# A change to a kernel

A Trainium2 kernel in Tile for eight cores. Each change is traced through the code before it is run; then its result is given, and at the end why.

## The inputs

From the reference program:

~~~python
D_MODEL = 1024
BATCH = 1
SEQ = 1024
DEPTH = 1
SSD_D_INNER = 1024
SSD_HEAD_DIM = 64
SSD_HEADS = SSD_D_INNER // SSD_HEAD_DIM
SSD_GROUPS = 2
SSD_D_STATE = 128
SSD_CONV = 4
SSD_CHUNK = 128
SSD_CONV_DIM = SSD_D_INNER + 2 * SSD_GROUPS * SSD_D_STATE
SSD_NORM_EPS = 1e-5
DA_HEADS = 8
DA_HEAD_DIM = 64
DA_WIDTH = DA_HEADS * 2 * DA_HEAD_DIM
ROPE_THETA = 500000.0
ROPE_DIM = DA_HEAD_DIM // 4
Q_BLOCK = 128
SUBLN_EPS = 1e-5
D_FF = 2816
FFN_CONV = 3
N_BRANCH = 2
NORM_EPS = 1e-6
IN_SPLITS = (
    SSD_D_INNER,
    SSD_D_INNER + SSD_CONV_DIM,
    SSD_D_INNER + SSD_CONV_DIM + SSD_HEADS,
    SSD_D_INNER + SSD_CONV_DIM + SSD_HEADS + DA_WIDTH,
    SSD_D_INNER + SSD_CONV_DIM + SSD_HEADS + 2 * DA_WIDTH,
    SSD_D_INNER + SSD_CONV_DIM + SSD_HEADS + 3 * DA_WIDTH,
)
IN_WIDTH = SSD_D_INNER + SSD_CONV_DIM + SSD_HEADS + 3 * DA_WIDTH + N_BRANCH * D_MODEL
kernel_name = 'hybrid_ssd_diffattn_gated_convffn'
~~~

The reference program's inputs, by name, type and shape, before any split over the cores:

~~~text
x: bfloat16 [1, 1024, 1024]
c: bfloat16 [1, 1024]
w_ada: bfloat16 [1, 1024, 6144]
b_ada: bfloat16 [1, 6144]
pre_norm1_w: bfloat16 [1, 1024]
w_in: bfloat16 [1, 1024, 7696]
conv_ssd_w: bfloat16 [1, 4, 1536]
conv_ssd_b: bfloat16 [1, 1536]
dt_bias: bfloat16 [1, 16]
a_log: bfloat16 [1, 16]
d_skip: bfloat16 [1, 16]
ssd_norm_w: bfloat16 [1, 1024]
w_ssd_o: bfloat16 [1, 1024, 1024]
lambda_q1: bfloat16 [1, 64]
lambda_k1: bfloat16 [1, 64]
lambda_q2: bfloat16 [1, 64]
lambda_k2: bfloat16 [1, 64]
subln_w: bfloat16 [1, 128]
w_attn_o: bfloat16 [1, 1024, 1024]
w_out: bfloat16 [1, 1024, 1024]
post_norm1_w: bfloat16 [1, 1024]
pre_norm2_w: bfloat16 [1, 1024]
w_up: bfloat16 [1, 1024, 5632]
conv_ffn_w: bfloat16 [1, 3, 5632]
conv_ffn_b: bfloat16 [1, 5632]
w_down: bfloat16 [1, 2816, 1024]
post_norm2_w: bfloat16 [1, 1024]
~~~

## The kernel

This version passes the check below. Parts that the changes do not touch are left out, as marked.

~~~python
import numpy as np
import ml_dtypes
import concourse.bass as bass
import concourse.tile as tile
from concourse import mybir
AF = mybir.ActivationFunctionType
ALU = mybir.AluOpType
BF = mybir.dt.bfloat16
F32 = mybir.dt.float32
AX = mybir.AxisListType.X
ALL = [list(range(8))]
NEG = -1.0e30
def input_shard_spec():
    return {}
def _const_bf():
    p = np.arange(128)
    ident = np.eye(128)
    u = (p[:, None] <= p[None, :]).astype(np.float32)
    sl = (p[:, None] > p[None, :]).astype(np.float32)
    mq = np.where(p[None, :] > p[:, None], NEG, 0.0)
    mk = np.where(p[:, None] > p[None, :], NEG, 0.0)
    ones = np.ones((128, 128))
    return np.concatenate([ident, u, sl, mq, mk, ones], axis=1).astype(ml_dtypes.bfloat16)
# ... lines 24 to 38 left out
def kernel(tc, ins, outs):
    nc = tc.nc
    V, S, G, T, Y = nc.vector, nc.scalar, nc.gpsimd, nc.tensor, nc.sync
    out = outs[0]
    pid = nc.partition_id()
    def dep(inst, on):
        tc.add_manual_dep(
            inst.ins, on.ins.name,
            mybir.DependencyInfo(mybir.DependencyClass.Sync, mybir.DependencyReason.DATA),
            reason="stream")
    chain = []
    def stream(out_ap, in_ap, depth=3):
        i = Y.dma_start(out=out_ap, in_=in_ap)
        if len(chain) >= depth:
            dep(i, chain[-depth])
        chain.append(i)
        return i
    with tc.sbuf_pool(name="c", bufs=1) as cp, tc.sbuf_pool(name="w", bufs=1) as wp, \
            tc.sbuf_pool(name="t", bufs=2) as tp, tc.psum_pool(name="ps", bufs=3) as pp:
        def ps(shape, dt=F32, name="ps"):
            return pp.tile(shape, dt, tag="ps", name=name, bufs=3)
        def ps2(name="S"):
            return pp.tile([128, 1024], F32, tag="S", name=name, bufs=2)
        TAGS = {"qb": ("pT", 4), "qr": ("pT", 4), "b512": ("pT", 4), "jk5": ("jk", 2)}
        def tt(shape, dt, name, bufs=2):
            tag, bufs = TAGS.get(name, (name, bufs))
            return tp.tile(shape, dt, tag=tag, name=name, bufs=bufs)
        R2 = 54 * 1024
        PR = R2
        P2 = PR + 32 * 1024
        HR = P2 + 40 * 1024
        def at(shape, dt, name, off):
            return wp.tile(shape, dt, name=name, offset=off)
# ... lines 72 to 81 left out
        wout = at([128, 8, 1024], BF, "wout", 36 * 1024)
        slots = [4096 * i for i in range(9)] + [P2 + 4096 * i for i in range(10)] + [PR + 4096 * i for i in range(8)]
        slots += [36 * 1024 + 4096 * i for i in range(4)] + [0, 4096]
        wup = [at([128, 8, 256], BF, f"wup{i}", slots[i]) for i in range(22)]
        wdn = [at([128, 2, 1024], BF, f"wdn{i}", slots[22 + i]) for i in range(11)]
        og = at([128, 8, 1024], BF, "og", 16384)
        hTo = at([128, 8, 131], BF, "hTo", 43072)
        dgx = [at([128, 128], BF, f"dg{i}", 45184 + 256 * i) for i in range(7)] + [cp.tile([128, 128], BF, name="dg7")]
        gsend = at([128, 8, 2, 128], BF, "gsend", HR + 16448)
        fT = at([128, 22, 128], BF, "fT", HR + 16448)
        xr = at([128, 1027], BF, "xr", P2)
        xc = at([128, 1024], F32, "xc", P2 + 2080)
        xth = at([128, 1024], BF, "xth", P2 + 6176)
        bsend = at([128, 8, 3, 128], BF, "bsend", P2 + 8224)
        bcx = at([128, 4, 128], F32, "bcx", P2 + 14368)
        dec = at([128, 2, 8, 128], BF, "dec", P2)
        cbm = at([128, 8, 128], BF, "cbm", P2 + 4096)
        pvb = at([128, 8, 128], BF, "pvb", P2 + 6144)
        laU = at([128, 8, 2, 128], BF, "laU", P2 + 8224)
        xdt = at([128, 16, 64], BF, "xdt", P2 + 8192)
        xde = at([128, 16, 64], BF, "xde", P2 + 10240)
        eaT = at([128, 1024], BF, "eaT", P2 + 14336)
        B0 = P2 + 16416
        kT = at([128, 1024], BF, "kT", B0)
        qT = at([128, 1024], BF, "qT", B0 + 2048)
        cq = at([128, 2048], BF, "cq", B0 + 4096)
        va = at([128, 8, 128], BF, "va", B0 + 8192)
        brecv = at([128, 8, 3, 128], BF, "brecv", B0 + 10272)
        sz = at([128, 1024], BF, "sz", B0 + 16416)
        xsT = at([128, 1024], BF, "xsT", B0 + 18464)
        ysend = at([128, 8, 128], BF, "ysend", B0 + 20512)
        hT = at([128, 8, 1027], BF, "hT", HR)
        x1 = at([128, 1024], F32, "x1", HR)
        yn = at([128, 8, 128], BF, "yn", HR + 4096)
        ms_ = at([128, 8, 128], BF, "ms_", HR + 6144)
        mT = at([128, 8, 128], BF, "mT", HR + 8192)
        x1b = at([128, 1024], BF, "x1b", HR + 10240)
        hT2 = at([128, 8, 130], BF, "hT2", HR + 12288)
        x2 = at([128, 1024], BF, "x2", HR + 14368)
        w_ada = ins["w_ada"][0]
        w_in = ins["w_in"][0]
        w_up = ins["w_up"][0]
        xd_ = ins["x"][0]
        def kp(ap):
            return ap.rearrange("(k p) n -> p k n", p=128)
        def r128(v):
            return v.rearrange("(k p) -> k p", p=128)
        t1 = cp.tile([106, 128], BF, name="t1")
        S.dma_start(out=t1[0:8, :], in_=r128(ins["c"][0]))
        xo = cp.tile([128, 1024], BF, name="xo")
        stream(xo[:], xd_[bass.ds(pid * 128, 128), :])
        cb = cp.tile([128, 768], BF, name="cb")
        S.dma_start(out=cb[:], in_=nc.inline_tensor(_const_bf(), name="cbf")[:, :])
        IDN, U, SL, MQ, MK, ONE = [cb[:, 128 * i:128 * i + 128] for i in range(6)]
        S.dma_start(out=t1[16:24, :], in_=r128(ins["pre_norm2_w"][0]))
        S.dma_start(out=t1[8:16, :], in_=r128(ins["pre_norm1_w"][0]))
        S.dma_start(out=t1[24:72, :], in_=r128(ins["b_ada"][0]))
        stream(ada1[:], kp(w_ada[:, bass.ds(pid * 256, 256)]))
        for i in range(8):
# ... lines 141 to 143 left out
        pq_ = cp.tile([128, 128], BF, name="pq_")
# ... lines 145 to 155 left out
        def ld(w, n, depth=2):
            for q in range(4):
                stream(w[:, 2 * q:2 * q + 2, :], kp(ins[n][0][256 * q:256 * q + 256, :]), depth)
        def ld_up(i, depth=2):
            o = 256 * (i // 2) + 2816 * (i % 2)
            stream(wup[i][:], kp(w_up[:, o:o + 256]), depth)
        def ld_dn(i):
            stream(wdn[i][:], kp(ins["w_down"][0][256 * i:256 * i + 256, :]))
        ld(wso, "w_ssd_o")
        ld(wao, "w_attn_o")
        nhalf = cp.tile([128, 8], F32, name="nhalf")
        V.memset(nhalf[:], -0.5)
        def rsqrt(dst, src, scale, eps, name):
            n = src.shape[-1]
            tmp = tt([128, n], F32, "rs" + name)
            V.tensor_scalar(tmp[:], src, scale, eps, ALU.mult, ALU.add)
            G.tensor_tensor(dst, tmp[:], nhalf[:, 0:n], ALU.pow)
        pc = ps([128, 8], BF)
        T.transpose(pc[:], t1[0:8, :], IDN[0:8, 0:8])
        ct = cp.tile([128, 8], F32, name="ct")
        V.tensor_copy(ct[:], pc[:])
        cth = cp.tile([128, 8], F32, name="cth")
        S.activation(cth[:], ct[:], AF.Tanh, scale=0.5)
        csl = cp.tile([128, 8], BF, name="csl")
        V.scalar_tensor_tensor(csl[:], cth[:], 1.0, ct[:], ALU.add, ALU.mult)
        def modvec(wt, nb, name, extra=None):
            nt = nb + (extra is not None)
            ms = cp.tile([128, nt], F32, name="ms" + name)
# ... lines 184 to 190 left out
            mg = cp.tile([128, 8, nt], F32, name="mg" + name)
# ... lines 192 to 195 left out
        def own_scale(dst):
            ssx = cp.tile([128, 1], F32, name="ssx")
            jk = tt([128, 1024], BF, "jk")
            S.activation(jk[:], xo[:], AF.Square, accum_out=ssx[:])
            rsqrt(dst, ssx[:], 1.0 / 1024, 1e-6, "x")
# ... lines 201 to 203 left out
        PT0 = cp.tile([128, 72], F32, name="PT0")
        V.tensor_copy(PT0[:], pt0[:])
        wu = ps([128, 512])
        for _ in range(12):
            T.matmul(wu[:], lhsT=IDN, rhs=cb[:, 0:512], start=True, stop=True)
        V.memset(hT[:, :, 0:3], 0.0)
        sh1 = cp.tile([128, 8], F32, name="sh1")
        A1 = cp.tile([128, 8], F32, name="A1")
        for j in range(4):
            first_dg = V.tensor_scalar(dgx[j][:], IDN, m1[:, j, 2:3], None, ALU.mult)
        V.tensor_tensor(sh1[:].rearrange("p (r j) -> p r j", j=2), m1[:, 0:4, 0:2], PT0[:, 24:32].rearrange("p (r j) -> p r j", j=2), ALU.add)
        V.tensor_tensor(A1[:].rearrange("p (r j) -> p r j", j=2), m1[:, 4:8, 0:2], PT0[:, 32:40].rearrange("p (r j) -> p r j", j=2), ALU.add)
        V.scalar_tensor_tensor(A1[:], A1[:], 1.0, PT0[:, 8:16], ALU.add, ALU.mult)
        for j in range(4, 8):
            V.tensor_scalar(dgx[j][:], IDN, m1[:, j, 2:3], None, ALU.mult)
        for g in range(2):
            for k in range(8):
                if k % 4 == 0:
                    big = ps2()
                px = big[:, 512 * (k % 2):512 * (k % 2) + 512] if k % 4 < 2 else ps([128, 512])
                for i in range(4):
                    T.matmul(px[:, 128 * i:128 * i + 128], lhsT=xt[4 * g + i][:, 128 * k:128 * k + 128], rhs=dgx[4 * g + i][:], start=True, stop=True)
                dst = hT[:, k, 3 + 512 * g:3 + 512 * g + 512]
                if k % 2 == 0:
                    S.activation(dst, px[:, 0:512], AF.Identity, bias=sh1[:, k:k + 1], scale=A1[:, k:k + 1])
                else:
                    V.tensor_scalar(dst, px[:, 0:512], A1[:, k:k + 1], sh1[:, k:k + 1], ALU.mult, ALU.add)
        def rows(dst, src):
            dep(G.dma_start(out=dst, in_=src), first_dg)
        rows(t1[72:76, :], r128(ins["conv_ssd_b"][0, 1024:1536]))
        for j in range(4):
            rows(t1[76 + 4 * j:80 + 4 * j, :], r128(ins["conv_ssd_w"][0, j, 1024:1536]))
        rows(t1[92:93, :], ins["conv_ssd_b"][:, bass.ds(pid * 128, 128)])
        rows(t1[93:97, :], ins["conv_ssd_w"][0, :, bass.ds(pid * 128, 128)])
        rows(t1[97:105, :], r128(ins["ssd_norm_w"][0]))
        rows(t1[105:106, :], ins["subln_w"][:, :])
        lamv = cp.tile([128, 4, 64], BF, name="lamv")
        for j, n in enumerate(("lambda_q1", "lambda_k1", "lambda_q2", "lambda_k2")):
            rows(lamv[:, j, :], ins[n][0, :].partition_broadcast(128))
        dtv = cp.tile([128, 2, 2], BF, name="dtv")
        rows(dtv[:, 0, :], ins["dt_bias"][0, bass.ds(pid * 2, 2)].partition_broadcast(128))
        rows(dtv[:, 1, :], ins["a_log"][0, bass.ds(pid * 2, 2)].partition_broadcast(128))
        dsk = cp.tile([128, 1], BF, name="dsk")
        for h in range(2):
            rows(dsk[64 * h:64 * h + 64, :], ins["d_skip"][0, bass.ds(pid * 2 + h, 1)].partition_broadcast(64))
        pn_w = cp.tile([16, 128], BF, name="pn_w")
        rows(pn_w[0:8, :], r128(ins["post_norm1_w"][0]))
        rows(pn_w[8:16, :], r128(ins["post_norm2_w"][0]))
        t2 = cp.tile([88, 128], BF, name="t2")
        t3 = cp.tile([88, 128], BF, name="t3")
        for j in range(2):
            rows(t2[44 * j:44 * j + 44, :], r128(ins["conv_ffn_w"][0, j]))
        rows(t3[0:44, :], r128(ins["conv_ffn_w"][0, 2]))
        rows(t3[44:88, :], r128(ins["conv_ffn_b"][0]))
        pt = ps([128, 106], BF)
        T.transpose(pt[:], t1[:], IDN[0:106, 0:106])
        PT1 = cp.tile([128, 106], F32, name="PT1")
        V.tensor_copy(PT1[:], pt[:])
        hw = cp.tile([128, 25], F32, name="hw")
        V.tensor_scalar(hw[:], PT1[:, 72:97], 0.5, None, ALU.mult)
        def qk_proj(j, g):
            p_ = ps2()
            for k in range(8):
                T.matmul(p_[:, 0:512], lhsT=wqkv[:, k, 128 * j:128 * j + 128], rhs=hT[:, k, 3 + 512 * g:515 + 512 * g], start=k == 0, stop=k == 7)
            qb = tt([128, 512], BF, "qb")
            S.activation(qb[:], p_[:, 0:512], AF.Copy, scale=0.125 if j == 0 else 1.0)
            return qb
        def qk_rot(j, g, qb):
            dst = (qT, kT)[j]
            sl_ = slice(512 * g, 512 * g + 512)
            p2_ = ps([128, 512])
            T.matmul(p2_[:], lhsT=pq_[:], rhs=qb[:], start=True, stop=True)
            qr = tt([128, 512], BF, "qr")
            V.tensor_tensor(qr[:], p2_[:], cq[:, 1024 + 512 * g:1536 + 512 * g], ALU.mult)
            V.tensor_tensor(dst[:, sl_], qb[:], cq[:, sl_], ALU.mult)
            V.tensor_tensor(dst[:, sl_], dst[:, sl_], qr[:], ALU.add)
        dtr = cp.tile([128, 8, 2], F32, name="dtr")
        def v_tiles(i0, n):
            p_ = ps([128, 3, 130])
            for i in range(n):
                for k in range(8):
                    t0 = 3 + 128 * (i0 + i)
                    T.matmul(p_[:, i, :], lhsT=hT[:, k, t0:t0 + 128], rhs=wqkv[:, k, 256:386], start=k == 0, stop=k == 7)
            S.copy(va[:, i0:i0 + n, :], p_[:, 0:n, 0:128])
            V.tensor_copy(dtr[:, i0:i0 + n, :], p_[:, 0:n, 128:130])
        V.memset(xr[:, 0:3], 0.0)
        def xs_half(g):
            px = ps([128, 512])
            for k in range(8):
                T.matmul(px[:], lhsT=wxs[:, k, :], rhs=hT[:, k, 3 + 512 * g:515 + 512 * g], start=k == 0, stop=k == 7)
            S.copy(xr[:, 3 + 512 * g:515 + 512 * g], px[:])
            S.activation(xc[:, 512 * g:512 * g + 512], px[:], AF.Identity, bias=hw[:, 20:21], scale=hw[:, 24:25])
        def a2a(dst, src):
            with tc.collective(replica_groups=ALL, shared_outs=[dst], sems=1) as cc:
                inc = cc.remote_dma_broadcast_einops(dst, src, remote_sem=cc.sems[0], rearrange="R p S f -> S p R f")
                cc.wait_inc(cc.sems[0], inc, acquire=[dst])
        q0 = qk_proj(0, 0)
        k0 = qk_proj(1, 0)
        qk_rot(0, 0, q0)
        q1 = qk_proj(0, 1)
        qk_rot(1, 0, k0)
# ... lines 305 to 307 left out
        qk_rot(1, 1, k1)
        bct = cp.tile([128, 4, 128], BF, name="bct")
        bcs = cp.tile([128, 4, 128], BF, name="bcs")
        def bc_proj(b2):
            pb = ps([128, 2, 131])
            for j in range(2):
                b = 2 * b2 + j
                for k in range(8):
                    T.matmul(pb[:, j, :], lhsT=wbc[:, k, 128 * b:128 * b + 128], rhs=hTo[:, k, :], start=k == 0, stop=k == 7)
            for j in range(2):
                b = 2 * b2 + j
                S.activation(bcx[:, b, :], pb[:, j, 3:131], AF.Identity, bias=hw[:, b:b + 1], scale=hw[:, 16 + b:17 + b])
            for tap in range(3):
                for j in range(2):
                    b = 2 * b2 + j
                    V.scalar_tensor_tensor(bcx[:, b, :], pb[:, j, tap:tap + 128], hw[:, 4 + 4 * tap + b:5 + 4 * tap + b], bcx[:, b, :], ALU.mult, ALU.add)
        def bc_send():
            S.activation(bct[:], bcx[:], AF.Tanh)
            V.scalar_tensor_tensor(bcs[:].rearrange("p a b -> p (a b)"), bct[:].rearrange("p a b -> p (a b)"), 1.0, bcx[:].rearrange("p a b -> p (a b)"), ALU.add, ALU.mult)
            for g in range(2):
                for j in range(2):
                    V.tensor_copy(bsend[:, 4 * g:4 * g + 4, j, :], bcs[:, g + 2 * j, :].unsqueeze(1).to_broadcast([128, 4, 128]))
        def bc_send2():
            pbt = ps([128, 2, 128], BF)
            for g in range(2):
                T.transpose(pbt[:, g, :], bcs[:, g, :], IDN)
            for g in range(2):
                S.copy(bsend[:, 4 * g:4 * g + 4, 2, :], pbt[:, g, :].unsqueeze(1).to_broadcast([128, 4, 128]))
            a2a(brecv[:].rearrange("p r a b -> p r (a b)"), bsend[:].rearrange("p r a b -> p r (a b)"))
        lj = cp.tile([128, 64], F32, name="lj")
        ls = cp.tile([128, 2], F32, name="ls")
        for j in range(2):
            V.scalar_tensor_tensor(lj[:], lamv[:, 2 * j, :], 1.0, lamv[:, 2 * j + 1, :], ALU.mult, ALU.mult, accum_out=ls[:, j:j + 1])
        le = cp.tile([128, 2], F32, name="le")
        S.activation(le[:], ls[:], AF.Exp)
        lamc = cp.tile([128, 2], F32, name="lamc")
        V.memset(lamc[:, 0:1], 1.0)
        V.scalar_tensor_tensor(lamc[:, 1:2], le[:, 1:2], -0.2, le[:, 0:1], ALU.add, ALU.subtract)
        av = cp.tile([128, 2], F32, name="av")
        S.activation(av[:], dtv[:, 1, :], AF.Exp)
        sub8 = cp.tile([128, 1], F32, name="sub8")
        V.tensor_scalar(sub8[:], PT1[:, 105:106], 0.8, None, ALU.mult)
        asend = cp.tile([128, 8, 128], BF, name="asend")
        att = {}
        def a1(i):
            cols = 128 * (i + 1)
            pS = [ps2(), ps2()]
            for lo in range(0, cols, 512):
                hi = min(cols, lo + 512)
                for s in range(2):
                    T.matmul(pS[s][:, lo:hi], lhsT=qT[64 * s:64 * s + 64, 128 * i:128 * i + 128], rhs=kT[64 * s:64 * s + 64, lo:hi], start=True, stop=hi != cols)
            for s in range(2):
                T.matmul(pS[s][:, cols - 128:cols], lhsT=IDN, rhs=MQ, start=False, stop=True)
            nm = tt([128, 2], F32, "nm")
            att["S", i] = (pS, nm)
        def a2max(i, s):
            pS, nm = att["S", i]
            V.reduce_max(nm[:, s:s + 1], pS[s][:, 0:128 * (i + 1)], axis=AX, negate=True)
        def a2exp(i):
            pS, nm = att["S", i]
            cols = 128 * (i + 1)
            sm = tt([128, 2], F32, "sm")
            pr = [tt([128, 1024], BF, "P", 4) for _ in range(2)]
            for s in range(2):
                S.activation(pr[s][:, 0:cols], pS[s][:, 0:cols], AF.Exp, bias=nm[:, s:s + 1], accum_out=sm[:, s:s + 1])
            att["P", i] = (pr, sm)
        def a3(i):
            pr, sm = att["P", i]
            rc = tt([128, 2], F32, "rc")
            V.reciprocal(rc[:], sm[:])
            V.tensor_tensor(rc[:], rc[:], lamc[:], ALU.mult)
            dg = tt([128, 2, 128], BF, "dga")
            for s in range(2):
                V.tensor_scalar(dg[:, s, :], IDN, rc[:, s:s + 1], None, ALU.mult)
            att["P", i] = (pr, dg)
        def c1(i):
            pr, dg = att["P", i]
            pbs = []
            for b0 in range(0, i + 1, 4):
                nb = min(4, i + 1 - b0)
                pt_ = ps([128, 4, 128])
                for j in range(b0, b0 + nb):
                    for s in range(2):
                        T.matmul(pt_[:, j - b0, :], lhsT=pr[s][:, 128 * j:128 * j + 128], rhs=dg[:, s, :], start=s == 0, stop=s == 1)
                pb_ = tt([128, 4, 128], BF, "pT", 4)
                S.copy(pb_[:, 0:nb, :], pt_[:, 0:nb, :])
                pbs.append((b0, nb, pb_))
            att["T", i] = pbs
        def c2(i):
            if i % 4 == 3:
                att["o"] = pp.tile([128, 4, 128], F32, tag="o", name="po", bufs=1)
            po = att["o"]
            for b0, nb, pb_ in att["T", i]:
                for j in range(b0, b0 + nb):
                    T.matmul(po[:, i % 4, :], lhsT=pb_[:, j - b0, :], rhs=va[:, j, :], start=j == 0, stop=j == i)
            oq = tt([128, 128], BF, "oq")
            so = tt([128, 1], F32, "so")
            S.activation(oq[:], po[:, i % 4, :], AF.Square, accum_out=so[:])
            att["O", i] = (po, so)
        def c3(i):
            po, so = att["O", i]
            ro = tt([128, 1], F32, "ro")
            rsqrt(ro[:], so[:], 1.0 / 128, 1e-5, "o")
            att["R", i] = ro
        def c4(i):
            obb = tt([128, 128], BF, "obb")
            V.tensor_scalar(obb[:], att["O", i][0][:, i % 4, :], att["R", i][:], None, ALU.mult)
            att["B", i] = obb
        def d1(i):
            pt2 = ps([128, 128], BF)
            T.transpose(pt2[:], att["B", i][:], IDN)
            S.activation(asend[:, i, :], pt2[:], AF.Copy, scale=sub8[:])
        dt = cp.tile([128, 8, 2], F32, name="dt")
        la = cp.tile([128, 8, 2], F32, name="la")
        de = cp.tile([128, 2, 8, 2], F32, name="de")
        pv = [cp.tile([128, 128], F32, name=f"pv{j}") for j in range(3)]
        dD = cp.tile([128, 128], BF, name="dD")
        dskf = cp.tile([128, 1], F32, name="dskf")
        yrecv = cp.tile([128, 8, 128], BF, name="yrecv")
        grecv = cp.tile([128, 8, 2, 128], BF, name="grecv")
        GB = cp.tile([128, 2, 1024], BF, name="GB")
        CF = cp.tile([128, 4, 44], F32, name="CF")
        A2 = cp.tile([128, 8], F32, name="A2")
        mod2 = cp.tile([128, 32], F32, name="mod2")
        sh2 = mod2[:, 8:16]
        def f_dt1():
            dtb = dtv[:, 0, :].unsqueeze(1).to_broadcast([128, 8, 2])
            V.tensor_tensor(dt[:], dtr[:], dtb, ALU.add)
            S.activation(dt[:], dt[:], AF.Softplus)
        def f_conv():
            for tap in range(3):
                V.scalar_tensor_tensor(xc[:], xr[:, tap:tap + 1024], hw[:, 21 + tap:22 + tap], xc[:], ALU.mult, ALU.add)
        lab = cp.tile([128, 8, 2], BF, name="lab")
        def f_dt2():
            V.scalar_tensor_tensor(la[:], dt[:], -1.0, av[:].unsqueeze(1).to_broadcast([128, 8, 2]), ALU.mult, ALU.mult)
            V.tensor_copy(lab[:], la[:])
            V.tensor_tensor(laU[:], U.unsqueeze(1).unsqueeze(1).to_broadcast([128, 8, 2, 128]), lab[:].unsqueeze(3).to_broadcast([128, 8, 2, 128]), ALU.mult)
        def f_pd():
            pd = ps([128, 32])
            labf = lab[:].rearrange("p c h -> p (c h)")
            T.matmul(pd[:, 0:16], lhsT=SL, rhs=labf, start=True, stop=True)
            T.matmul(pd[:, 16:32], lhsT=ONE, rhs=labf, start=True, stop=True)
            S.activation(de[:].rearrange("p a c h -> p (a c h)"), pd[:], AF.Exp)
        def f_xs2():
            S.activation(xth[:], xc[:], AF.Tanh)
            V.scalar_tensor_tensor(xsT[:], xth[:], 1.0, xc[:], ALU.add, ALU.mult)
            V.tensor_copy(dskf[:], dsk[:])
            V.tensor_scalar(dD[:], IDN, dskf[:], None, ALU.mult)
        def f_z(g):
            pz = ps([128, 512])
            for k in range(8):
                T.matmul(pz[:], lhsT=wz[:, k, :], rhs=hT[:, k, 3 + 512 * g:515 + 512 * g], start=k == 0, stop=k == 7)
            zt = tt([128, 512], F32, "f512", 3)
            S.activation(zt[:], pz[:], AF.Tanh, scale=0.5)
            V.scalar_tensor_tensor(sz[:, 512 * g:512 * g + 512], zt[:], 1.0, pz[:], ALU.add, ALU.mult)
        def f_ea():
            for g in range(2):
                pe = ps([128, 4, 128])
                for h in range(2):
                    T.matmul(pe[64 * h:64 * h + 64, :, :], lhsT=ONE[:, 0:64], rhs=laU[:, 4 * g:4 * g + 4, h, :], start=True, stop=True)
                S.activation(eaT[:, 512 * g:512 * g + 512].rearrange("p (c t) -> p c t", c=4), pe[:], AF.Exp)
        def f_dec(h):
            for g in range(2):
                pe = ps([128, 4, 128])
                T.matmul(pe[:], lhsT=SL, rhs=laU[:, 4 * g:4 * g + 4, h, :], start=True, stop=True)
                S.activation(dec[:, h, 4 * g:4 * g + 4, :], pe[:], AF.Exp)
        def f_xt():
            pxt = ps([128, 8, 128], BF)
            for c in range(8):
                T.transpose(pxt[:, c, :], xsT[:, 128 * c:128 * c + 128], IDN)
            V.tensor_tensor(xdt[:], pxt[:].rearrange("p c (h d) -> p (c h) d", h=2), dt[:].rearrange("p c h -> p (c h)").unsqueeze(2).to_broadcast([128, 16, 64]), ALU.mult)
            V.tensor_tensor(xde[:], xdt[:], de[:, 0].rearrange("p c h -> p (c h)").unsqueeze(2).to_broadcast([128, 16, 64]), ALU.mult)
        def f_cb():
            for g in range(2):
                pcb = ps([128, 4, 128])
                for c in range(4):
                    T.matmul(pcb[:, c, :], lhsT=brecv[:, 4 * g + c, 0, :], rhs=brecv[:, 4 * g + c, 1, :], start=True, stop=True)
                V.tensor_tensor(cbm[:, 4 * g:4 * g + 4, :], pcb[:], U.unsqueeze(1).to_broadcast([128, 4, 128]), ALU.mult)
        def f_wt():
            for h in range(2):
                V.tensor_tensor(dec[:, h], cbm[:], dec[:, h], ALU.mult)
        def f_state():
            V.memset(pvb[:, 0, :], 0.0)
            for g in range(2):
                pst = ps([128, 4, 128])
                for c in range(4):
                    cc_ = 4 * g + c
                    if cc_ == 7:
                        continue
                    T.matmul(pst[:, c, :], lhsT=brecv[:, cc_, 2, :], rhs=xde[:, 2 * cc_:2 * cc_ + 2, :].rearrange("p h d -> p (h d)"), start=True, stop=True)
                for c in range(4):
                    cc_ = 4 * g + c
# ... lines 500 to 507 left out
                    G.tensor_copy(pvb[:, cc_ + 1, :], new[:])
        def f_y(g):
            p1 = ps([128, 512])
            p2 = ps([128, 512])
            T.matmul(p1[:], lhsT=dD[:], rhs=xsT[:, 512 * g:512 * g + 512], start=True, stop=False)
            for c in range(4):
                cc_ = 4 * g + c
                for h in range(2):
                    T.matmul(p1[64 * h:64 * h + 64, 128 * c:128 * c + 128], lhsT=xdt[:, 2 * cc_ + h, :], rhs=dec[:, h, cc_, :], start=False, stop=c == 3)
                T.matmul(p2[:, 128 * c:128 * c + 128], lhsT=pvb[:, cc_, :], rhs=brecv[:, cc_, 1, :], start=True, stop=True)
            ya = tt([128, 512], F32, "f512", 3)
            V.tensor_tensor(ya[:], p2[:], eaT[:, 512 * g:512 * g + 512], ALU.mult)
            V.tensor_tensor(ya[:], ya[:], p1[:], ALU.add)
            V.scalar_tensor_tensor(ysend[:, 4 * g:4 * g + 4, :].rearrange("p a b -> p (a b)"), ya[:], 0.5, sz[:, 512 * g:512 * g + 512], ALU.mult, ALU.mult)
            if g == 1:
                a2a(yrecv[:], ysend[:])
        def f_gate(a, g):
            pg = ps([128, 512])
            for k in range(8):
                T.matmul(pg[:], lhsT=wg[:, k, 128 * a:128 * a + 128], rhs=hT[:, k, 3 + 512 * g:515 + 512 * g], start=k == 0, stop=k == 7)
            S.activation(gsend[:, 4 * g:4 * g + 4, a, :], pg[:].rearrange("p (r t) -> p r t", r=4), AF.Tanh, scale=0.5)
            if a == 1 and g == 1:
                a2a(grecv[:].rearrange("p r a t -> p r (a t)"), gsend[:].rearrange("p r a t -> p r (a t)"))
        def f_gb():
# ... lines 532 to 536 left out
            g12 = cp.tile([128, 16], BF, name="g12")
# ... lines 538 to 541 left out
            gr = cp.tile([16, 128], BF, name="gr")
            V.tensor_copy(gr[:], pgr[:])
            for a in range(2):
                for hf in range(2):
                    pgb = ps([128, 512])
                    for c in range(4):
                        j = 8 * a + 4 * hf + c
                        T.matmul(pgb[:, 128 * c:128 * c + 128], lhsT=IDN[0:16, j:j + 1].to_broadcast([16, 128]), rhs=gr[:], start=True, stop=True)
                    S.copy(GB[:, a, 512 * hf:512 * hf + 512], pgb[:])
            for j, t_ in enumerate((t2, t3)):
                pcf = ps([128, 88], BF)
                T.transpose(pcf[:], t_[:], IDN[0:88, 0:88])
                V.tensor_copy(CF[:, 2 * j:2 * j + 2, :].rearrange("p a b -> p (a b)"), pcf[:])
        def f_yn():
# ... lines 556 to 565 left out
            for g in range(2):
                V.tensor_scalar(dgy[:, g, :], IDN, yrs[:, g:g + 1], None, ALU.mult)
                T.matmul(py[:, g, :], lhsT=ONE, rhs=dgy[:, g, :], start=True, stop=True)
            for r in range(8):
                V.scalar_tensor_tensor(yn[:, r, :], yrecv[:, r, :], PT1[:, 97 + r:98 + r], py[:, r // 4, :], ALU.mult, ALU.mult)
        def f_so(hf):
            pz = ps([128, 4, 128])
            for c in range(4):
                for r in range(8):
                    T.matmul(pz[:, c, :], lhsT=wso[:, r, 512 * hf + 128 * c:512 * hf + 128 * c + 128], rhs=yn[:, r, :], start=r == 0, stop=r == 7)
            V.tensor_tensor(ms_[:, 4 * hf:4 * hf + 4, :], pz[:], grecv[:, 4 * hf:4 * hf + 4, 0, :], ALU.mult)
        def f_early():
            for i in range(9, 13):
                ld_up(i)
        def f_wout():
            ld(wout, "w_out")
        def f_mod2():
            att["m2"] = modvec(ada2, 4, "2")
            for i in range(9):
                ld_up(i)
        order = list(range(7, -1, -1))
        hto = lambda: V.tensor_copy(hTo[:], hT[:, :, bass.ds(pid * 128, 131)])
        f1 = [[lambda: v_tiles(3, 3), lambda: v_tiles(6, 2), hto],
              [lambda: bc_proj(0), lambda: bc_proj(1), f_dt1],
              [lambda: xs_half(1), f_conv],
              [lambda: f_gate(0, 1), f_xs2],
              [lambda: f_gate(1, 0), f_pd],
              [lambda: f_gate(1, 1), f_cb],
              [lambda: f_z(0), f_wout],
              [lambda: f_y(0)]]
        f2 = [[lambda: xs_half(0)],
              [bc_send, f_mod2, bc_send2],
              [lambda: f_gate(0, 0), f_dt2],
              [f_ea, lambda: f_dec(0)],
              [lambda: f_dec(1), f_xt],
              [f_state, f_wt],
              [lambda: f_z(1), f_gb],
              [lambda: f_y(1), f_early]]
        E_ = mybir.EngineType
        with tc.manual_schedule(engines={E_.PE, E_.Activation, E_.DVE}):
            for t_ in range(9):
                cur = order[t_] if t_ < 8 else None
                p1_ = order[t_ - 1] if t_ >= 1 else None
                p2_ = order[t_ - 2] if t_ >= 2 else None
                if cur is not None:
                    a1(cur)
                    a2max(cur, 0)
                    a2max(cur, 1)
                    a2exp(cur)
                if p2_ is not None:
                    c4(p2_)
                    d1(p2_)
                if cur is not None:
                    for f in f1[t_]:
                        f()
                if p1_ is not None:
                    c2(p1_)
                if cur is not None:
                    for f in f2[t_]:
                        f()
                if p1_ is not None:
                    c3(p1_)
                if cur is not None:
                    a3(cur)
                    c1(cur)
            c4(order[7])
            d1(order[7])
        arecv = cp.tile([128, 8, 128], BF, name="arecv")
        a2a(arecv[:], asend[:])
        V.tensor_scalar(grecv[:], grecv[:], 0.5, 0.5, ALU.mult, ALU.add)
        f_yn()
        f_so(0)
        f_so(1)
        pm = ps2()
        first = None
        for hf in range(2):
            p_a = ps([128, 4, 128])
            for c in range(4):
                for r in range(8):
                    i = T.matmul(p_a[:, c, :], lhsT=wao[:, r, 512 * hf + 128 * c:512 * hf + 128 * c + 128], rhs=arecv[:, r, :], start=r == 0, stop=r == 7)
                    first = first or i
            mb = tt([128, 4, 128], BF, "b512")
            gsl = slice(4 * hf, 4 * hf + 4)
            V.tensor_tensor(mb[:], p_a[:], grecv[:, gsl, 1, :], ALU.mult)
            V.tensor_tensor(mT[:, gsl, :], mb[:], ms_[:, gsl, :], ALU.add)
            for r in range(4 * hf, 4 * hf + 4):
                for h2 in range(2):
                    T.matmul(pm[:, 512 * h2:512 * h2 + 512], lhsT=mT[:, r, :], rhs=wout[:, r, 512 * h2:512 * h2 + 512], start=r == 0, stop=r == 7)
        for i in range(13, 19):
            ld_up(i, 3)
            if i == 13:
                dep(chain[-1], first)
        for i in range(19, 22):
            ld_up(i, 3)
        for i in range(9):
            ld_dn(i)
        def row_rsqrt(halves, name):
            st = tt([128, 2], F32, "st" + name)
            for hf in range(2):
                jk = tt([128, 512], BF, "jk5")
                S.activation(jk[:], halves[hf], AF.Square, accum_out=st[:, hf:hf + 1])
            sm = tt([128, 1], F32, "sm" + name)
            V.tensor_scalar(sm[:], st[:, 0:1], st[:, 1:2], 1024e-6, ALU.add, ALU.add)
            r = tt([128, 1], F32, "r" + name)
            G.tensor_tensor(r[:], sm[:], nhalf[:, 0:1], ALU.pow)
            return r
        rm = row_rsqrt([pm[:, 0:512], pm[:, 512:1024]], "m")
        xas = []
        for hf in range(2):
            xa = tt([128, 512], F32, "f512", 3)
            V.tensor_tensor(xa[:], pm[:, 512 * hf:512 * hf + 512], GB[:, 0, 512 * hf:512 * hf + 512], ALU.mult)
            xas.append(xa)
        for hf in range(2):
            sl_ = slice(512 * hf, 512 * hf + 512)
            V.scalar_tensor_tensor(x1b[:, sl_], xas[hf][:], rm[:], xo[:, sl_], ALU.mult, ALU.add)
        st2 = tt([128, 2], F32, "sth")
        for hf in range(2):
# ... lines 683 to 688 left out
        dg2 = cp.tile([128, 128], BF, name="dg2")
# ... lines 690 to 704 left out
        hs = cp.tile([128, 8, 2], BF, name="hs")
        V.tensor_copy(hs[:], hT2[:, :, 128:130])
        hal = cp.tile([128, 9, 16], BF, name="hal")
# ... lines 708 to 714 left out
        def up(b):
            pu = pus[b] = ps([128, 2, 130])
            for a in range(2):
                wt = wup[2 * (b // 2) + a]
                for k in range(8):
                    T.matmul(pu[:, a, 2:130], lhsT=wt[:, k, 128 * (b % 2):128 * (b % 2) + 128], rhs=hT2[:, k, 2:130], start=k == 0, stop=k == 7)
        def up_halo(b):
            pu = pus[b]
            for a in range(2):
                wt = wup[2 * (b // 2) + a]
                for k in range(8):
                    T.matmul(pu[:, a, 0:2], lhsT=wt[:, k, 128 * (b % 2):128 * (b % 2) + 128], rhs=hT2[:, k, 0:2], start=k == 0, stop=k == 7)
        def up_all(b):
            pu = pus[b] = ps([128, 2, 130])
            for a in range(2):
                wt = wup[2 * (b // 2) + a]
                for k in range(8):
                    T.matmul(pu[:, a, :], lhsT=wt[:, k, 128 * (b % 2):128 * (b % 2) + 128], rhs=hT2[:, k, :], start=k == 0, stop=k == 7)
        def conv(b):
            pu = pus[b]
            cv = tt([128, 2, 128], F32, "cv", 3)
            for a in range(2):
                n = 22 * a + b
                S.activation(cv[:, a, :], pu[:, a, 2:130], AF.Identity, bias=CF[:, 3, n:n + 1], scale=CF[:, 2, n:n + 1])
                V.scalar_tensor_tensor(cv[:, a, :], pu[:, a, 1:129], CF[:, 1, n:n + 1], cv[:, a, :], ALU.mult, ALU.add)
                V.scalar_tensor_tensor(cv[:, a, :], pu[:, a, 0:128], CF[:, 0, n:n + 1], cv[:, a, :], ALU.mult, ALU.add)
            ge = tt([128, 128], F32, "ge", 3)
            S.activation(ge[:], cv[:, 0, :], AF.Gelu_apprx_tanh)
            G.tensor_tensor(fT[:, b, :], ge[:], cv[:, 1, :], ALU.mult)
        def down(b):
            for hf in range(2):
                T.matmul(pdn[:, 512 * hf:512 * hf + 512], lhsT=fT[:, b, :], rhs=wdn[b // 2][:, b % 2, 512 * hf:512 * hf + 512], start=b == 0, stop=b == 21)
# ... lines 747 to 774 left out
~~~

## The check

Each version is built for the chip and then run in the instruction-level simulator with its race detector on. The run must end, and the outputs must be finite and agree with the reference within bounds. A version can fail by a data race, a semaphore race, a deadlock, NaN or inf, wrong values, a read of memory that it has not written, or a refusal by the build. The simulator fills memory that was never written with NaN and refuses most reads of bytes that still belong to an earlier tile. Tile gives a tile its slot at its first write; tiles of one tag take their slots in the order in which the code first writes them, while other ready work may be reordered; a deadlock over slots is found when the kernel is built. The race detector takes semaphore waits and drains, with what follows from them, as order. Queue order serves between TensorE's matmuls and transposes, except in the row-tile case below; on another engine it does not order a compute instruction's write after an earlier compute instruction's read, whatever the distance. It also counts as data races, when nothing orders them, two engines on one PSUM bank and 32-partition quadrant, reads included; two matmuls from different row tiles of one tiling mode into one bank and quadrant; and two Pool instructions in which different Q7 cores both read or both write the same 16 partitions, the cores being counted from each operand's start partition. A wait on an engine's compute instruction covers its earlier compute instructions. Most reads of SBUF or PSUM bytes last written under another tensor's name are refused, padding included.

## Change 1, to the kernel above

~~~diff
--- before.py
+++ after.py
@@ -90,10 +90,11 @@
         gsend = at([128, 8, 2, 128], BF, "gsend", HR + 16448)
         fT = at([128, 22, 128], BF, "fT", HR + 16448)
         xr = at([128, 1027], BF, "xr", P2)
-        xc = at([128, 1024], F32, "xc", P2 + 2080)
+        xc = at([128, 1024], BF, "xc", P2 + 2080)
         xth = at([128, 1024], BF, "xth", P2 + 6176)
         bsend = at([128, 8, 3, 128], BF, "bsend", P2 + 8224)
-        bcx = at([128, 4, 128], F32, "bcx", P2 + 14368)
+        bcx = at([128, 4, 128], BF, "bcx", P2 + 14368)
+        bcr = at([128, 4, 131], BF, "bcr", P2 + 4128)
         dec = at([128, 2, 8, 128], BF, "dec", P2)
         cbm = at([128, 8, 128], BF, "cbm", P2 + 4096)
         pvb = at([128, 8, 128], BF, "pvb", P2 + 6144)
@@ -261,6 +262,12 @@
         V.tensor_copy(PT1[:], pt[:])
         hw = cp.tile([128, 25], F32, name="hw")
         V.tensor_scalar(hw[:], PT1[:, 72:97], 0.5, None, ALU.mult)
+        cdg = at([128, 20, 128], BF, "cdg", HR + 16448)
+        for n_ in range(16):
+            b, tap = n_ // 4, n_ % 4
+            G.tensor_scalar(cdg[:, n_, :], IDN, hw[:, 4 + 4 * tap + b:5 + 4 * tap + b], None, ALU.mult)
+        for tap in range(4):
+            G.tensor_scalar(cdg[:, 16 + tap, :], IDN, hw[:, 21 + tap:22 + tap], None, ALU.mult)
         def qk_proj(j, g):
             p_ = ps2()
             for k in range(8):
@@ -292,7 +299,14 @@
             for k in range(8):
                 T.matmul(px[:], lhsT=wxs[:, k, :], rhs=hT[:, k, 3 + 512 * g:515 + 512 * g], start=k == 0, stop=k == 7)
             S.copy(xr[:, 3 + 512 * g:515 + 512 * g], px[:])
-            S.activation(xc[:, 512 * g:512 * g + 512], px[:], AF.Identity, bias=hw[:, 20:21], scale=hw[:, 24:25])
+        def xs_conv(g):
+            px = ps([128, 512])
+            sl_ = slice(512 * g, 512 * g + 512)
+            for tap in range(4):
+                T.matmul(px[:], lhsT=cdg[:, 16 + tap, :], rhs=xr[:, tap + 512 * g:tap + 512 * g + 512], start=tap == 0, stop=tap == 3)
+            S.activation(xth[:, sl_], px[:], AF.Tanh, bias=hw[:, 20:21])
+            S.activation(xc[:, sl_], px[:], AF.Identity, bias=hw[:, 20:21])
+            V.scalar_tensor_tensor(xsT[:, sl_], xth[:, sl_], 1.0, xc[:, sl_], ALU.add, ALU.mult)
         def a2a(dst, src):
             with tc.collective(replica_groups=ALL, shared_outs=[dst], sems=1) as cc:
                 inc = cc.remote_dma_broadcast_einops(dst, src, remote_sem=cc.sems[0], rearrange="R p S f -> S p R f")
@@ -314,13 +328,14 @@
                 b = 2 * b2 + j
                 for k in range(8):
                     T.matmul(pb[:, j, :], lhsT=wbc[:, k, 128 * b:128 * b + 128], rhs=hTo[:, k, :], start=k == 0, stop=k == 7)
-            for j in range(2):
-                b = 2 * b2 + j
-                S.activation(bcx[:, b, :], pb[:, j, 3:131], AF.Identity, bias=hw[:, b:b + 1], scale=hw[:, 16 + b:17 + b])
-            for tap in range(3):
-                for j in range(2):
-                    b = 2 * b2 + j
-                    V.scalar_tensor_tensor(bcx[:, b, :], pb[:, j, tap:tap + 128], hw[:, 4 + 4 * tap + b:5 + 4 * tap + b], bcx[:, b, :], ALU.mult, ALU.add)
+            S.copy(bcr[:, 2 * b2:2 * b2 + 2, :], pb[:])
+        def bc_conv():
+            pb = ps([128, 4, 128])
+            for b in range(4):
+                for tap in range(4):
+                    T.matmul(pb[:, b, :], lhsT=cdg[:, 4 * b + tap, :], rhs=bcr[:, b, tap:tap + 128], start=tap == 0, stop=tap == 3)
+            for b in range(4):
+                S.activation(bcx[:, b, :], pb[:, b, :], AF.Identity, bias=hw[:, b:b + 1])
         def bc_send():
             S.activation(bct[:], bcx[:], AF.Tanh)
             V.scalar_tensor_tensor(bcs[:].rearrange("p a b -> p (a b)"), bct[:].rearrange("p a b -> p (a b)"), 1.0, bcx[:].rearrange("p a b -> p (a b)"), ALU.add, ALU.mult)
@@ -355,11 +370,12 @@
             for lo in range(0, cols, 512):
                 hi = min(cols, lo + 512)
                 for s in range(2):
-                    T.matmul(pS[s][:, lo:hi], lhsT=qT[64 * s:64 * s + 64, 128 * i:128 * i + 128], rhs=kT[64 * s:64 * s + 64, lo:hi], start=True, stop=hi != cols)
+                    first = T.matmul(pS[s][:, lo:hi], lhsT=qT[64 * s:64 * s + 64, 128 * i:128 * i + 128], rhs=kT[64 * s:64 * s + 64, lo:hi], start=True, stop=hi != cols)
             for s in range(2):
                 T.matmul(pS[s][:, cols - 128:cols], lhsT=IDN, rhs=MQ, start=False, stop=True)
             nm = tt([128, 2], F32, "nm")
             att["S", i] = (pS, nm)
+            return first
         def a2max(i, s):
             pS, nm = att["S", i]
             V.reduce_max(nm[:, s:s + 1], pS[s][:, 0:128 * (i + 1)], axis=AX, negate=True)
@@ -393,16 +409,14 @@
                 S.copy(pb_[:, 0:nb, :], pt_[:, 0:nb, :])
                 pbs.append((b0, nb, pb_))
             att["T", i] = pbs
+        po = pp.tile([128, 4, 128], F32, tag="o", name="po", bufs=1)
         def c2(i):
-            if i % 4 == 3:
-                att["o"] = pp.tile([128, 4, 128], F32, tag="o", name="po", bufs=1)
-            po = att["o"]
             for b0, nb, pb_ in att["T", i]:
                 for j in range(b0, b0 + nb):
-                    T.matmul(po[:, i % 4, :], lhsT=pb_[:, j - b0, :], rhs=va[:, j, :], start=j == 0, stop=j == i)
+                    T.matmul(po[:, i % 2, :], lhsT=pb_[:, j - b0, :], rhs=va[:, j, :], start=j == 0, stop=j == i)
             oq = tt([128, 128], BF, "oq")
             so = tt([128, 1], F32, "so")
-            S.activation(oq[:], po[:, i % 4, :], AF.Square, accum_out=so[:])
+            S.activation(oq[:], po[:, i % 2, :], AF.Square, accum_out=so[:])
             att["O", i] = (po, so)
         def c3(i):
             po, so = att["O", i]
@@ -411,7 +425,7 @@
             att["R", i] = ro
         def c4(i):
             obb = tt([128, 128], BF, "obb")
-            V.tensor_scalar(obb[:], att["O", i][0][:, i % 4, :], att["R", i][:], None, ALU.mult)
+            S.activation(obb[:], att["O", i][0][:, i % 2, :], AF.Copy, scale=att["R", i][:])
             att["B", i] = obb
         def d1(i):
             pt2 = ps([128, 128], BF)
@@ -434,14 +448,12 @@
             dtb = dtv[:, 0, :].unsqueeze(1).to_broadcast([128, 8, 2])
             V.tensor_tensor(dt[:], dtr[:], dtb, ALU.add)
             S.activation(dt[:], dt[:], AF.Softplus)
-        def f_conv():
-            for tap in range(3):
-                V.scalar_tensor_tensor(xc[:], xr[:, tap:tap + 1024], hw[:, 21 + tap:22 + tap], xc[:], ALU.mult, ALU.add)
         lab = cp.tile([128, 8, 2], BF, name="lab")
         def f_dt2():
             V.scalar_tensor_tensor(la[:], dt[:], -1.0, av[:].unsqueeze(1).to_broadcast([128, 8, 2]), ALU.mult, ALU.mult)
             V.tensor_copy(lab[:], la[:])
-            V.tensor_tensor(laU[:], U.unsqueeze(1).unsqueeze(1).to_broadcast([128, 8, 2, 128]), lab[:].unsqueeze(3).to_broadcast([128, 8, 2, 128]), ALU.mult)
+            for g in range(2):
+                G.tensor_tensor(laU[:, 4 * g:4 * g + 4], U.unsqueeze(1).unsqueeze(1).to_broadcast([128, 4, 2, 128]), lab[:, 4 * g:4 * g + 4].unsqueeze(3).to_broadcast([128, 4, 2, 128]), ALU.mult)
         def f_pd():
             pd = ps([128, 32])
             labf = lab[:].rearrange("p c h -> p (c h)")
@@ -449,8 +461,6 @@
             T.matmul(pd[:, 16:32], lhsT=ONE, rhs=labf, start=True, stop=True)
             S.activation(de[:].rearrange("p a c h -> p (a c h)"), pd[:], AF.Exp)
         def f_xs2():
-            S.activation(xth[:], xc[:], AF.Tanh)
-            V.scalar_tensor_tensor(xsT[:], xth[:], 1.0, xc[:], ALU.add, ALU.mult)
             V.tensor_copy(dskf[:], dsk[:])
             V.tensor_scalar(dD[:], IDN, dskf[:], None, ALU.mult)
         def f_z(g):
@@ -587,49 +597,58 @@
         hto = lambda: V.tensor_copy(hTo[:], hT[:, :, bass.ds(pid * 128, 131)])
         f1 = [[lambda: v_tiles(3, 3), lambda: v_tiles(6, 2), hto],
               [lambda: bc_proj(0), lambda: bc_proj(1), f_dt1],
-              [lambda: xs_half(1), f_conv],
-              [lambda: f_gate(0, 1), f_xs2],
-              [lambda: f_gate(1, 0), f_pd],
-              [lambda: f_gate(1, 1), f_cb],
-              [lambda: f_z(0), f_wout],
-              [lambda: f_y(0)]]
+              [bc_conv, f_dt2, lambda: xs_conv(0)],
+              [lambda: xs_conv(1), f_xs2, f_pd, f_ea, lambda: f_dec(0)],
+              [lambda: f_dec(1), f_xt, f_cb],
+              [f_state, f_wt],
+              [lambda: f_y(0)],
+              [lambda: f_gate(1, 0), f_early]]
         f2 = [[lambda: xs_half(0)],
-              [bc_send, f_mod2, bc_send2],
-              [lambda: f_gate(0, 0), f_dt2],
-              [f_ea, lambda: f_dec(0)],
-              [lambda: f_dec(1), f_xt],
-              [f_state, f_wt],
-              [lambda: f_z(1), f_gb],
-              [lambda: f_y(1), f_early]]
-        E_ = mybir.EngineType
-        with tc.manual_schedule(engines={E_.PE, E_.Activation, E_.DVE}):
-            for t_ in range(9):
-                cur = order[t_] if t_ < 8 else None
-                p1_ = order[t_ - 1] if t_ >= 1 else None
-                p2_ = order[t_ - 2] if t_ >= 2 else None
-                if cur is not None:
-                    a1(cur)
-                    a2max(cur, 0)
-                    a2max(cur, 1)
-                    a2exp(cur)
-                if p2_ is not None:
-                    c4(p2_)
-                    d1(p2_)
-                if cur is not None:
-                    for f in f1[t_]:
-                        f()
-                if p1_ is not None:
-                    c2(p1_)
-                if cur is not None:
-                    for f in f2[t_]:
-                        f()
-                if p1_ is not None:
-                    c3(p1_)
-                if cur is not None:
-                    a3(cur)
-                    c1(cur)
-            c4(order[7])
-            d1(order[7])
+              [lambda: xs_half(1), f_mod2],
+              [bc_send, lambda: f_z(0), bc_send2],
+              [lambda: f_z(1)],
+              [lambda: f_gate(0, 0)],
+              [lambda: f_gate(0, 1), f_gb],
+              [lambda: f_y(1)],
+              [lambda: f_gate(1, 1), f_wout]]
+        def nosync(inst, on):
+            tc.add_manual_dep(
+                inst.ins, on.ins.name,
+                mybir.DependencyInfo(mybir.DependencyClass.NoSync, mybir.DependencyReason.DATA),
+                reason="order")
+        def warm(n, after):
+            for _ in range(n):
+                nosync(T.matmul(po[:, 2:4, :], lhsT=IDN, rhs=cb[:, 0:256], start=True, stop=True), after)
+        firsts = []
+        for t_ in range(9):
+            cur = order[t_] if t_ < 8 else None
+            p1_ = order[t_ - 1] if t_ >= 1 else None
+            p2_ = order[t_ - 2] if t_ >= 2 else None
+            if cur is not None:
+                firsts.append(a1(cur))
+                a2max(cur, 0)
+                a2max(cur, 1)
+                a2exp(cur)
+            if p2_ is not None:
+                c4(p2_)
+                d1(p2_)
+            if cur is not None:
+                for f in f1[t_]:
+                    f()
+            if p1_ is not None:
+                c2(p1_)
+            if cur is not None:
+                for f in f2[t_]:
+                    f()
+            if p1_ is not None:
+                c3(p1_)
+            if cur is not None:
+                a3(cur)
+                c1(cur)
+        c4(order[7])
+        d1(order[7])
+        for i_ in firsts:
+            warm(16, i_)
         arecv = cp.tile([128, 8, 128], BF, name="arecv")
         a2a(arecv[:], asend[:])
         V.tensor_scalar(grecv[:], grecv[:], 0.5, 0.5, ALU.mult, ALU.add)
~~~

### Trace

1. Hunks in order.
 - `xc` and `bcx` become BF. New `bcr` is 1048 bytes at `P2 + 4128`.
 - New `cdg`, 20×128 BF (5120 bytes) at `HR + 16448`, is filled by 20 Pool `tensor_scalar`.
 - `xs_half` loses its activation. New `xs_conv` convolves on TensorE into a `ps` tile and writes `xth`, `xc`, `xsT`.
 - `bc_proj` copies `pb` to `bcr`. New `bc_conv` writes `bcx`.
 - `a1` returns its last score matmul.
 - One `po` tile serves all `c2`, indexed `i % 2`. `c4` moves to ScalarE.
 - `f_conv` is removed, `f_dt2` builds `laU` on Pool in two pieces, and `f_xs2` loses two lines.
 - `f1` and `f2` are reordered, `manual_schedule` is removed, and `warm` matmuls into `po[:, 2:4, :]` are added with NoSync edges.

2. Byte ranges relative to P2: `xr` 0–2054, `xc` 2080–4128, `bcr` 4128–5176, `xth` 6176–8224, `bsend` 8224–14368 (8·3·128·2 = 6144), `bcx` 14368–15392. Later users: `dec` 0–4096, `cbm` 4096–6144, `pvb` 6144–8192, `laU` 8224–12320, `xdt` 8192–10240, `xde` 10240–12288, `eaT` 14336–16384. `bcr` touches neither `xc` nor `xth`. `cbm` covers `bcr`, but it is first written by `f_cb` at t_=4, after `bc_conv` reads `bcr` at t_=2. That pair closes.

3. Does `cdg` collide with `gsend`? `cdg` is HR+16448–21568 and `gsend` HR+16448–20544. The last `cdg` read is `xs_conv(1)` in `f1[3]`; the first `gsend` write is `f_gate(0, 0)` in `f2[4]`. The lifetimes do not overlap. `hT` ends at HR+16432. Which tiles of lines 72 to 81 reach this range is not shown.

4. Is the convolution arithmetic kept? For `bcx`, tap 3 uses `hw[:, 16 + b]`, as the old activation did, and taps 0–2 use `4 + 4 * tap + b`. For xs, taps use columns 21–24 with bias 20. `bcr[:, b, tap:tap + 128]` ends at 131 for tap 3. `xr[:, tap + 512 * g ...]` ends at 1027 for g=1, tap 3. Values and bounds agree. `xs_conv(0)` reads columns 0–514, written by the memset and `xs_half(0)`.

5. Operands: Pool reads `IDN`, `hw`, `U` and `lab`, all in SBUF, and writes SBUF, so the no-PSUM rule holds. `c4` uses `AF.Copy` with a `[128, 1]` scale, the form already in `d1`. `bc_conv`'s `pb` is 4·128·4 = 2048 bytes, one bank.

6. Lifetimes under the new lists. t_=2 runs `[bc_conv, f_dt2, lambda: xs_conv(0)]`, then `[bc_send, lambda: f_z(0), bc_send2]`. Formerly `bc_send` and `bc_send2` ran in `f2[1]` and `f_dt2` in `f2[2]`. Now `f_dt2` writes `laU[:, 4 * g:4 * g + 4]` at P2+8224–12320, and after that, in code, `bc_send` writes `bsend[:, 4 * g:4 * g + 4, j, :]` from P2+8224. `laU` is read only later, by `f_ea`, `f_dec(0)` (t_=3) and `f_dec(1)` (t_=4). Two tiles now claim the same 4096 bytes with crossed lifetimes. Can this be resolved by delaying one of them?

7. Which is written first? `laU` needs `dtr` (from `v_tiles`, t_=0), the Softplus of `f_dt1` and two small VectorE ops. `bsend` needs `bc_proj`, `bc_conv` (which itself needs `cdg`), the Identity activations, the Tanh and the `bcs` product. `laU` is earlier in code and has the shorter chain, so it takes its bytes first. `bsend` must then wait for the release of `laU`, which depends on every accessor, `f_dec(1)` included.

8. Can `f_ea` and `f_dec` run ahead while `bsend` waits? `manual_schedule` is gone, so ready work may be reordered. Their operands are `ONE`, `SL` and `laU`. Their `pe` tiles are of tag `ps` with three slots, first written in code order. `pbt` of `bc_send2` comes before them and keeps its slot until `S.copy(bsend[:, 4 * g:4 * g + 4, 2, :], ...)` has run, which waits for `bsend`. Two slots are left.

9. `f_ea` takes both with its g=0 and g=1 `pe`; each is freed by the `eaT` activation. `eaT` starts at P2+14336 and `bsend` ends at P2+14368, so they share 32 bytes.
 - Suppose `eaT` must come after `bsend`, as in the code. Then both `pe` slots and `pbt` are held, `f_dec(0)` gets no `ps` slot, `laU` is never released and `bsend` never starts.
 - Suppose `eaT` takes its bytes first. `f_dec` then proceeds and `laU` can be released, but `bsend` still needs the release of `eaT`, whose last reader is `f_y(1)` (`V.tensor_tensor(ya[:], p2[:], eaT[...])`). `f_y` reads `brecv[:, cc_, 1, :]`, which only the `a2a` from `bsend` fills.

 Both branches close a cycle.

10. What if `bsend` were written before `laU`? Then `laU` waits for the `a2a` to read `bsend`, and no cycle forms: `bc_send` does not need `laU`. That requires the scheduler to reverse the code order although `laU` is ready sooner. It remains a narrow escape.

11. Could the result instead be a bad read? If overlapping tiles were only ordered access by access in code order, `f_ea` would read bytes last written as `bsend`, which the check refuses. Tile, however, grants a slot at first write and frees it after all accessors, so the crossed lifetimes show up as waiting.

12. Remaining places. `f_wout` now follows `f_gate(1, 1)` and `f_early` follows `f_y(1)` of t_=6, so those loads come after the last readers of their own bytes. `pvb` at t_=5 follows the last `xth` read at t_=3. `f_mod2` now follows `xs_half(1)`. The `modvec` and `f_gb` bodies are left out in part and are not judged.

13. `warm` uses `start=True` on `po[:, 2:4, :]`, in the bank where `c2` accumulates in columns 0–255. The Trainium skill's PSUM page says a `first_mm` matmul clears the written-bits of the whole bank on the written quadrants. A `warm` matmul placed inside an open `c2` group would make the next `j` overwrite the sum. The NoSync edge only puts `warm` after a score matmul. Whether Tile keeps the two in code order because they share `po` is not settled by the printed lines, so wrong values are possible but come later.

14. Ranking. The crossed lifetimes of `laU` and `bsend`, with `eaT` closing the second branch, stall on the natural order and are met during the build's scheduling, before any value exists. The `warm` hazard is only possible. A read refused under another name is the second reading of the same fault, and a reversed `laU`/`bsend` order is the way to a pass. The forecast is a deadlock over slots.

Verdict before the run: it deadlocks (chance of passing: 13 in 100).

### Result

The version deadlocked.

~~~text
concourse.bass_interp.DeadlockException: Deadlock detected!
Tile bsend_179 (needed by I-933, InstTensorCopy from kernel.py::350) is waiting for a slot of tag 'offset=96288 bytes=6144 bufs=1 align_bytes=32' of pool 'w' (bufs=1); live tiles on the bytes of that tag's free slots: laU_185.
Tile ps_1010 (needed by I-1011, InstMatmult from kernel.py::482) is waiting for a slot of tag 'ps' (without tag= or offset=, a tile's tag is its name) of pool 'ps' (bufs=3); all of that tag's slots are held by ps_1002, ps_1006, ps_930.
Tile P_1160 (needed by I-1162, InstActivation from kernel.py::388) is waiting for a slot of tag 'P' (without tag= or offset=, a tile's tag is its name) of pool 't' (bufs=4); all of that tag's slots are held by P_1073, P_1074, P_979, P_980.
Tile S_1278 (needed by I-1280, InstMatmult from kernel.py::373) is waiting for a slot of tag 'S' (without tag= or offset=, a tile's tag is its name) of pool 'ps' (bufs=2); all of that tag's slots are held by S_1150, S_1151.
If the tiles on a line above must be live at the same time, raise bufs= for their tag or give some of them another tag.
If tiles on the same bytes must be live at the same time, give one of them other bytes, for example with offset= or a larger ring window.
Core 0, ins I-934, InstTensorCopy from kernel.py::350 deadlocked waiting for instruction I-933, InstTensorCopy from kernel.py::350 to start in instruction I-934
Core 0, ins I-937, InstRemoteDMABroadcastHostgenTriggerAnt from kernel.py::312 deadlocked waiting for instruction I-934, InstTensorCopy from kernel.py::350 to complete in instruction I-937
Core 0, ins I-937, InstRemoteDMABroadcastHostgenTriggerAnt from kernel.py::312 deadlocked waiting for instruction I-916, InstTensorCopy from kernel.py::344 to complete in instruction I-937
Core 0, ins I-937, InstRemoteDMABroadcastHostgenTriggerAnt from kernel.py::312 deadlocked waiting for instruction I-917, InstTensorCopy from kernel.py::344 to complete in instruction I-937
[cut]
~~~

## Trying a fix

Steps 6 to 9 found it: `bsend_179` waits on `laU_185`. `f_dec`'s `ps_1010` finds `ps_1002` and `ps_1006` held by `f_ea`, and `ps_930` by `bc_send2`. The repair must put `laU`'s first write after `bsend`'s last use, so `f_dt2` follows `bc_send2`. The message is cut.

~~~diff
--- before.py
+++ after.py
@@ -598,5 +598,5 @@
         f1 = [[lambda: v_tiles(3, 3), lambda: v_tiles(6, 2), hto],
               [lambda: bc_proj(0), lambda: bc_proj(1), f_dt1],
-              [bc_conv, f_dt2, lambda: xs_conv(0)],
+              [bc_conv, lambda: xs_conv(0)],
               [lambda: xs_conv(1), f_xs2, f_pd, f_ea, lambda: f_dec(0)],
               [lambda: f_dec(1), f_xt, f_cb],
@@ -606,5 +606,5 @@
         f2 = [[lambda: xs_half(0)],
               [lambda: xs_half(1), f_mod2],
-              [bc_send, lambda: f_z(0), bc_send2],
+              [bc_send, lambda: f_z(0), bc_send2, f_dt2],
               [lambda: f_z(1)],
               [lambda: f_gate(0, 0)],
~~~

`laU` now follows `bsend` and its send in code, and still precedes `f_pd`, `f_ea` and `f_dec`. `eaT`, `xdt` and `xde` come later still, so code order itself is a schedule without a cycle. The byte counts do not change. The main risk is `warm` in the bank of `po`: its matmuls should wait for ScalarE's earlier reads, but a misplaced one would spoil a sum. Left-out tiles are a smaller risk. A pass is likelier than not. Chance of passing: 72 in 100.

The patched version passed the check.

The pass, in a run and not on a chip, confirms that code order without crossed lifetimes has a schedule. It cures the fault. Forming `laU` before or beside `bsend` is given up, and the two VectorE operations of `f_dt2` move too; Pool still builds `laU`. "The repair must put `laU`'s first write after `bsend`'s last use" is too strong: the message also offers other bytes. The run did not test `warm`'s position alone.

## Why change 1 failed

Of tiles placed by offset that overlap, Tile keeps the first writes in program order, each waiting for the last use of the tiles written earlier on its bytes; this is settled from the tools' source. So `laU` had to come first, whatever the length of its chain. Before the change `f_dt2` stood in `f2[2]`, after `bc_send2` in `f2[1]`, and that order protected these bytes.

The overlap of `eaT` with the end of `bsend` stays and is harmless once `laU` comes after the send.

On a chip. The build stops while the instructions are being ordered, so no program exists and nothing reaches a chip.

The trace in hindsight. The forecast was right, by the real cause, and steps 6 to 9 decided it. The first branch of step 9, with `eaT` behind `bsend`, is the one that the held slots fit. Its second branch and step 10's reversed order are closed off by the rule that overlapping first writes keep program order. Step 11's refused read did not come. The `warm` doubt of step 13 stands in the patched version too, which keeps `po[:, 2:4, :]` and `start=True`; the pass shows no wrong values there in that run. Steps 3 and 12 left lines 72 to 81, `modvec` and `f_gb` unjudged.

To carry over. When a reorder moves a first write ahead of another tile placed by offset on the same bytes, list both lifetimes in the new code order and check that the earlier tile's last reader needs nothing produced or held by work waiting for the later one, shared PSUM slots included.
